# A change to a kernel

A Trainium2 kernel in raw Bass. Each change is traced through the code before it is run; then its result is given, and at the end why.

## The inputs

From the reference program:

~~~python
D_MODEL = 1024
BATCH = 1
SEQ = 512
DEPTH = 1
PLE_DIM = 256
M_HEADS = 4
M_HEAD_DIM = 128
M_WIDTH = M_HEADS * M_HEAD_DIM
M_CONV = 4
M_CHUNK = 64
DA_HEADS = 4
DA_HEAD_DIM = 64
DA_V_DIM = 2 * DA_HEAD_DIM
DA_QK_WIDTH = DA_HEADS * 2 * DA_HEAD_DIM
DA_WIDTH = DA_HEADS * DA_V_DIM
Q_BLOCK = 128
REL_BUCKETS = 32
REL_MAX_DIST = 128
D_FF = 2816
FFN_CONV = 3
N_BRANCHES = 2
EPS = 1e-6
NEG_BIG = -1e30
SPLITS = (M_WIDTH, M_WIDTH, M_WIDTH, M_WIDTH, M_HEADS, M_HEADS,
          DA_QK_WIDTH, DA_QK_WIDTH, DA_WIDTH, N_BRANCHES * D_MODEL)
IN_COLS = sum(SPLITS)
_first_inputs = first_inputs
DEPTH_2 = 2
N_MIXERS = 3
BLOCK = 128
NORM_EPS = 1e-6
SB_HEADS = 16
SB_HEAD_DIM = 64
SB_WIDTH = SB_HEADS * SB_HEAD_DIM
MLA_HEADS = 8
MLA_NOPE_DIM = 128
MLA_ROPE_DIM = 64
MLA_QK_DIM = MLA_NOPE_DIM + MLA_ROPE_DIM
MLA_V_DIM = 128
MLA_Q_RANK = 256
MLA_KV_RANK = 128
MLA_WIDTH = MLA_HEADS * MLA_V_DIM
ROPE_THETA = 10000.0
SWA_HEADS = 16
SWA_KV_HEADS = 4
SWA_HEAD_DIM = 64
H_A = 8
def setup_inputs(seed=0):
    out = dict(first_inputs(seed))
    for name, value in second_inputs(seed + 1).items():
        if name != "x":
            out[name + "_2"] = value
    for name, value in third_inputs(seed + 2).items():
        if name != "x":
            out[name + "_3"] = value
    return out
def setup_inputs(seed=0):
    import zlib
    import numpy as np
    out = dict(_drawn_inputs(seed))
    spreads = {}
    factors = {'m_conv_b': 7.518,
     'norm_ple_g': 8.0,
     'l0_norm_2': 8.0,
     'l1_norm_2': 8.0,
     'l1_q_a_norm_2': 8.0,
     'l1_kv_a_norm_2': 8.0,
     'l1_q_head_norm_2': 8.0,
     'l1_k_head_norm_2': 8.0,
     'norm_post_g_3': 23.424,
     'b_ada_3': 8.0,
     'norm_pre_g_3': 8.0,
     'sgu_ln_g_3': 6.527,
     'sgu_ln_b_3': 6.444,
     'sgu_b_3': 6.519,
     'fox_b_f_3': 3.939,
     'gnorm_a_g_3': 5.737,
     'gnorm_b_g_3': 5.94}
    for name, (base, spread) in spreads.items():
        noise = np.random.default_rng([zlib.crc32(name.encode()), seed]).standard_normal(out[name].shape)
        drawn = base * np.exp(spread * noise) if base else spread * noise
        out[name] = __import__('jax').numpy.asarray(drawn.astype(out[name].dtype))
    for name, factor in factors.items():
        out[name] = (out[name] * factor).astype(out[name].dtype)
    return out
~~~

## The kernel

This version passes the check below. Parts that the changes do not touch are left out, as marked.

~~~python
from contextlib import ExitStack
import numpy as np
import concourse.bass as bass
from concourse import mybir
F32 = mybir.dt.float32
F32R = mybir.dt.float32r
ALU = mybir.AluOpType
ACT = mybir.ActivationFunctionType
AX = mybir.AxisListType
P = 128
S = 512
D = 1024
DT = D // P
NQ = S // P
# ... lines 15 to 18 left out
M_HEADS, M_W, M_CONV = 4, 512, 4
DA_HEADS, DA_W, DA_D = 4, 512, 64
# ... lines 21 to 24 left out
MLA_HEADS, MLA_ROPE = 8, 64
# ... lines 26 to 28 left out
EPS = 1e-6
NEG = -1e30
NREL = P + S
BLK = [S - P * i for i in range(NQ)]
OFF = [0, 512, 896, 1152]
ZOFF = [0, 512, 1024, 896]
STRIPS = sum(BLK)
NADA = 36
PCOLS = dict(
# ... lines 38 to 40 left out
    eps=1, eps2=1, eps_da=1, rel=4)
CCOLS = dict(ident=128, ones=128, tri=128, nots=128, neg=128, flip=128, causal=128, trig=512)
NCONR = 768
def offsets(cols):
    at, out = 0, {}
# ... lines 46 to 50 left out
COFF, NCON = offsets(CCOLS)
G_IF, G_OG, G_VM, G_MQK = 0, 1, 3, 5
G_VD, G_DQK = 9, 11
# ... lines 54 to 60 left out
G_FFN2 = G_OUT3 + 4
G_FF = G_FFN2 + 3 * CH
G_U, G_VG, G_FV, G_FQK, G_OUT4 = (G_FF + 1, G_FF + 4), G_FF + 2, G_FF + 5, G_FF + 7, G_FF + 11
FOX_TILES = FOX_HEADS * NQ
# ... lines 65 to 70 stand in the diff
ARENA_N = 17472
def build(nc, x_in, p_in, par_in, con_in, hot_in, rows_in, sguw_in, w_in, ada_in, rel_tmp, out, stage):
    with ExitStack() as ctx:
        def sb(name, shape, dt=F32):
            return ctx.enter_context(nc.sbuf_tensor(name, shape, dt))
        sems = {}
        def sem(name):
            if name not in sems:
                sems[name] = ctx.enter_context(nc.semaphore(name))
            return sems[name]
        X = sb("X", [P, DT, S])
        HH = sb("HH", [P, DT, S], F32R)
        HL = sb("HL", [P, DT, S], F32R)
        YH = sb("YH", [P, DT, S], F32R)
        YL = sb("YL", [P, DT, S], F32R)
# ... lines 86 to 89 left out
        CON = sb("CON", [P, NCON])
# ... lines 91 to 94 left out
        COLS = sb("COLS", [P, 64])
        SHIFT = sb("SHIFT", [P, 48], F32R)
        ARENA = sb("ARENA", [P, ARENA_N])
        PS = ctx.enter_context(nc.psum_tensor("PS", [P, 8, S], F32))
        PSF = PS[:, :, :].rearrange("p b n -> p (b n)")
        def par(name, i=0, rows=slice(0, P)):
            return PAR[rows, bass.ds(POFF[name] + i, 1)]
        def con(name):
            return CON[:, COFF[name]:COFF[name] + CCOLS[name]]
        IDENT, ONES, CAUSAL, NEGM = (con(n) for n in ("ident", "ones", "causal", "neg"))
# ... lines 105 to 107 left out
        LAT = 5
        def pick(h, k):
            return CON[0:k, COFF["ident"] + h:COFF["ident"] + h + 1].to_broadcast([k, P])
        class Carve:
            def __init__(self, at=0):
                self.at = at
            def __call__(self, n):
                piece = ARENA[:, self.at:self.at + n]
                self.at += n
                assert self.at <= ARENA_N, self.at
                return piece
            def tiles(self, k, n=S):
                return self(k * n).rearrange("p (k n) -> p k n", k=k)
        a = Carve(ARENA_N - 10 * S)
        ACC2, FIRST, SQ, ACC1, NT, NRS = a(S), a(S), a.tiles(3), a(S), a.tiles(3), a(S)
# ... lines 123 to 136 stand in the diff
        a = Carve()
        CV, GE, GT = a.tiles(4), a.tiles(2), a.tiles(2)
        ada_at = a.at
        a = Carve(ada_at + 3 * 2048)
        PIN = a.tiles(2)
        a = Carve(14 * S)
        ADA = [a(2048) for _ in range(3)]
        CROW = a(D)
        CROWP = PSF[:, 4 * S:4 * S + D]
        ACC = ARENA[:, ada_at:ada_at + DT * S].rearrange("p (k n) -> p k n", k=DT)
# ... lines 147 to 161 left out
        LNB, SGW, SGB = a.tiles(2), a(1024).rearrange("p (h i) -> p h i", h=8), a(512).rearrange("p (q i) -> p q i", q=4)
# ... lines 163 to 169 left out
        def psb(b, rows=slice(0, P)):
            return PS[rows, b, :]
        @block.sync
        def _(sp):
# ... lines 174 to 177 left out
            sp.dma_start(CON[:, :], con_in).then_inc(sem("con_dma"), 16)
            sp.dma_start(WT[1][:, :], w_in[1]).then_inc(sem("w_dma1"), 16)
            def panel(g, s):
                sp.wait_ge(sem("w_lo"), g - 1)
                sp.dma_start(WT[s][:, :], w_in[bass.ds(g, 1)].rearrange("a p n -> (a p) n")).then_inc(sem(f"w_dma{s}"), 16)
# ... lines 183 to 200 left out
            def ada(aidx, s, first=False):
                if not first:
                    sp.wait_ge(sem("ada_used"), aidx - 2)
                sp.dma_start(ADA[s], ada_in[bass.ds(aidx, 1)].rearrange("a p n -> (a p) n")).then_inc(sem(f"ada_dma{s}"), 16)
# ... lines 205 to 222 left out
        def _(pool):
            def low(g, s, width=PANEL):
                pool.wait_ge(sem("w_hi"), g + 1)
                for c in range(0, width, PANEL // 4):
                    e = slice(c, c + PANEL // 4)
# ... lines 228 to 230 left out
            with pool.Fori(0, (n_panels - 1) // 2) as i:
                low(2 * i + 1, 1)
                low(2 * i + 2, 0)
            if n_panels % 2 == 0:
# ... lines 235 to 246 stand in the diff
            def take():
                t = tiles[0]
                tiles[0] += 1
                b = t % 2
                if t >= 2:
                    pe.wait_ge(sem(f"a_free{b}"), t // 2)
                return b
            def exact3(o, w, r, first, last):
                i0 = nc.tensor.matmul(o, w[0], r[0], start=first, stop=False, skip_group_check=True)
                nc.tensor.matmul(o, w[0], r[1], start=False, stop=False, skip_group_check=True)
                i2 = nc.tensor.matmul(o, w[1], r[0], start=False, stop=last, skip_group_check=True)
                return i0, i2
            def wtile(s, kt, ncol, k, c0, c1, base=0):
                w = lambda t: t[s][:, base + k * ncol + c0:base + k * ncol + c1]
                return w(WH), w(WL)
            def used(g, i0):
                if not (isinstance(g, int) and g == 0):
                    i0.then_inc(sem("w_used"), 1)
            def feature_tiles(g, s, kt, ncol, rh, rl, cols, base=0, first_of_panel=True, bank=None, done="a_done"):
                for j, c in enumerate(cols):
                    b = take() if bank is None else bank(j)
                    for k in range(kt):
                        if kt == DT:
                            h_tile(k)
                        i0, i2 = exact3(psb(b), wtile(s, kt, ncol, k, c, c + P, base), (rh(k), rl(k)), k == 0, k == kt - 1)
                        if first_of_panel and j == 0 and k == 0:
                            used(g, i0)
                    i2.then_inc(sem(done), 1)
            def token_tiles(g, s, kt, ncol, width, nt):
                per = S // width
                for t0 in range(0, NQ, per):
                    for c in range(0, ncol, width):
                        b = take()
                        for q in range(per):
                            tok = slice(P * (t0 + q), P * (t0 + q + 1))
                            for k in range(kt):
                                h_tile(k)
                                i0, i2 = exact3(PS[:, b, q * width:(q + 1) * width], (nt[0][:, k, tok], nt[1][:, k, tok]),
# ... lines 285 to 287 left out
                        i2.then_inc(sem("a_done"), 1)
            h_hi, h_lo = (lambda k: HH[:, k, :]), (lambda k: HL[:, k, :])
            y_hi, y_lo = (lambda k: YH[:, k, :]), (lambda k: YL[:, k, :])
            def square(k):
                pe.wait_ge(sem("sq_ready"), n["sq"] + k + 1)
# ... lines 293 to 311 left out
            def raw_tile(g, c, b, src=(HH, HL), ncol=256, opens=False, sums=None, last=False, shift=None):
# ... lines 313 to 320 left out
                for k in range(DT):
                    h_tile(k)
                    w = wtile(s, DT, ncol, k, c, c + P)
                    i0 = nc.tensor.matmul(psb(b), w[0], src[0][:, k, :], start=k == 0, stop=False, skip_group_check=True)
                    i1 = nc.tensor.matmul(psb(b), w[0], src[1][:, k, :], start=False, stop=False, skip_group_check=True)
                    i2 = nc.tensor.matmul(psb(b), w[1], src[0][:, k, :], start=False, stop=k == DT - 1, skip_group_check=True)
# ... lines 327 to 330 left out
                    if sums == "tiles":
# ... lines 332 to 334 left out
                i2.then_inc(sem("a_done"), 1)
# ... lines 336 to 345 left out
            def panel_h(g):
                open_panel(g)
                feature_tiles(g, g % 2, 8, 256, h_hi, h_lo, (0, P))
            def v_panel(g):
                open_panel(g)
                token_tiles(g, g % 2, 8, 256, 256, (HH, HL))
            def out_gemm(g0, src, ready):
                for g in range(g0, g0 + 4):
                    open_panel(g)
                    for c in (0, P):
                        b = take()
                        for k in range(DT):
                            if g == g0 and c == 0:
                                pe.wait_ge(sem(ready), k + 1)
                            i0, i2 = exact3(psb(b), wtile(g % 2, 8, 256, k, c, c + P), (src[0][:, k, :], src[1][:, k, :]), k == 0, k == DT - 1)
                            if c == 0 and k == 0:
                                used(g, i0)
                        i2.then_inc(sem("a_done"), 1)
            fresh_h()
            open_panel(G_IF)
# ... lines 366 to 368 left out
            panel_h(G_OG + 1)
            for g in (G_VM, G_VM + 1):
                v_panel(g)
            pe.wait_ge(sem("hot_dma"), 16)
# ... lines 373 to 426 stand in the diff
                h, i = (v + 1) // NQ + 1, (v + 1) % NQ
                if h >= DA_HEADS:
                    return
                g = G_DQK + h
                for step in range(DA_STEPS[i], DA_STEPS[i + 1]):
                    c, k = divmod(step, DT)
                    if step == 0:
                        open_panel(g)
                    if k == 0:
                        dq["b"] = take()
                    i0, i2 = exact3(psb(dq["b"]), wtile(g % 2, 8, 256, k, P * c, P * c + P), (h_hi(k), h_lo(k)), k == 0, k == DT - 1)
                    if step == 0:
                        used(g, i0)
                    if k == DT - 1:
                        i2.then_inc(sem("a_done"), 1)
            def da_score(v):
# ... lines 443 to 447 left out
                for c in range(2):
                    r = slice(64 * c, 64 * c + 64)
                    m = nc.tensor.matmul(PS[:, b + c, 0:w], QB_[r, h % 2, P * j:w], KB_[r, h % 2, 0:w], start=True, stop=False,
                                         skip_group_check=True)
                pe.wait_ge(sem("dbias_ready"), h + 1)
                o = 512 * (h % 2) + 384 - P * j
                for c in range(2):
                    for part in (LBH, LBL):
                        m = nc.tensor.matmul(PS[:, b + c, 0:w], FLIP_R, part[:, o:o + w], start=False, stop=part is LBL,
                                             skip_group_check=True)
# ... lines 458 to 468 left out
            def da_squares(h):
                b = take()
                pe.wait_ge(sem("dsq_ready"), h + 1)
                nc.tensor.matmul(psb(b), ONES, SQB_, start=True, stop=True).then_inc(sem("a_done"), 1)
# ... lines 473 to 527 left out
                        i2.then_inc(sem("a_done"), 1)
# ... lines 529 to 607 left out
                    i2.then_inc(sem("a_done"), 1)
# ... lines 609 to 625 left out
                m.then_inc(sem("a_done"), 1)
# ... lines 627 to 637 left out
                        i2.then_inc(sem("a_done"), 1)
# ... lines 639 to 655 left out
                m.then_inc(sem("a_done"), 1)
# ... lines 657 to 662 left out
                m.then_inc(sem("a_done"), 1)
# ... lines 664 to 722 left out
            raw_tile(G_FF, 0, take(), ncol=P, opens=True, sums="tiles", shift=(1, SHIFT_BANKS[0]))
# ... lines 724 to 742 left out
                m.then_inc(sem("a_done"), 1)
            fq = dict(b=0)
            def fox_panel(v):
# ... lines 746 to 749 left out
                for step in range(FOX_STEPS[i], FOX_STEPS[i + 1]):
# ... lines 751 to 755 left out
                    i0, i2 = exact3(psb(fq["b"]), wtile(g % 2, 8, 256, k, P * c, P * c + P), (h_hi(k), h_lo(k)), k == 0, k == DT - 1)
# ... lines 757 to 759 left out
                        i2.then_inc(sem("a_done"), 1)
# ... lines 761 to 792 left out
            for v in range(FOX_TILES):
# ... lines 794 to 797 left out
                if v == 6:
                    gate_sums(0, range(4), take()).then_inc(sem("a_done"), 1)
                pe.wait_ge(sem("pn_ready"), n["att"] + v + 1)
                pe.wait_ge(sem("pt_ready"), n["att"] + v - 1)
# ... lines 802 to 809 left out
            gate_sums(1, (3,), b).then_inc(sem("a_done"), 1)
            g = open_panel(G_OUT4)
            ba, bb = take(), take()
            for ks in (range(4), range(4, DT)):
                for c, b in ((0, ba), (P, bb)):
                    for k in ks:
                        pe.wait_ge(sem("gy_ready"), k + 1)
                        i0, i2 = exact3(psb(b), wtile(g % 2, 8, 256, k, c, c + P), (y_hi(k), y_lo(k)), k == 0, k == DT - 1)
                        if c == 0 and k == 0:
                            used(g, i0)
                    if k == DT - 1:
                        i2.then_inc(sem("a_done"), 1)
            for g in range(G_OUT4 + 1, G_OUT4 + 4):
                open_panel(g)
                feature_tiles(g, g % 2, 8, 256, y_hi, y_lo, (0, P))
            norm_sum(two_parts=True)
            ffn(G_FFN3, sums="tiles", shift=2)
# ... lines 827 to 838 stand in the diff
                act.wait_ge(sem(f"w_dma{s}"), 16 * (g // 2 + 1))
                if g >= 2:
                    act.wait_ge(sem("w_used"), g - 1)
                nc.scalar.copy(WH[s][:, 0:width], WT[s][:, 0:width]).then_inc(sem("w_hi"), 1)
            def next_panel(g):
                if g + 1 < n_panels:
                    high(g + 1, (g + 1) % 2)
            def take():
                t = tiles[0]
                tiles[0] += 1
                act.wait_ge(sem("a_done"), t + 1)
                return t % 2
            def skip(k):
                tiles[0] += k
            def free(i, b):
                i.then_inc(sem(f"a_free{b}"), 1)
# ... lines 855 to 859 left out
            def square(src, k):
                if k >= 4:
                    act.wait_ge(sem("sq_acc"), n["acc"] + k - 3)
                f(SQ[:, (k - 1) % 3, :] if k else ACC1, src[:, k, :], ACT.Square).then_inc(sem("sq_ready"), 1)
# ... lines 864 to 872 left out
            def raw(gain, k0=0, k1=DT, dst=HH):
                for k in range(k0, k1):
                    fresh(k)
                    f(dst[:, k, :], X[:, k, :], ACT.Copy, scale=gain(k)).then_inc(sem("hh_ready"), 1)
                    square(X, k)
            def raw_after_post(gain, meanwhile):
                for k in range(DT):
                    fresh(k)
                    f(HH[:, k, :], X[:, k, :], ACT.Copy, scale=gain(k)).then_inc(sem("hh_ready"), 1)
                    f(SQP[:, k, :], X[:, k, :], ACT.Square).then_inc(sem("sq_ready"), 1)
# ... lines 883 to 887 left out
            def root():
                act.wait_ge(sem("ms_ready"), n["ms"])
                f(NRS, psb(3), ACT.Sqrt, scale=1.0 / D, bias=par("eps")).then_inc(sem("root_ready"), 1)
# ... lines 891 to 902 left out
                            act.wait_ge(sem("a_done"), last + 1)
# ... lines 904 to 922 left out
            def v_panel(g, dst, c0):
                next_panel(g)
                for q in range(2):
                    b = take()
                    free(nc.scalar.copy(dst[:, 2 * q:2 * q + 2, c0:c0 + 256], PS[:, b, :].rearrange("p (t n) -> p t n", t=2)), b)
# ... lines 928 to 943 left out
            def og_last():
                b = take_raw()
                free(f(OG[:, 1, :], psb(b), ACT.Sigmoid), b)
                next_panel(G_OG + 1)
            normalise(last=2, meanwhile=og_last)
            act.wait_ge(sem("az_ready"), 1)
            act.dma_start(HOT[0:33, 0:NREL], hot_in).then_inc(sem("hot_dma"), 16)
            f(LROW[4][0:4, :], LROW[4][0:4, :], ACT.Exp, scale=-1.0)
            act.drain()
            f(LROW[4][0:4, :], LROW[4][0:4, :], ACT.Ln, bias=1.0).then_inc(sem("lf_ready"), 1)
            for q in range(2):
# ... lines 955 to 997 stand in the diff
                next_panel(g)
                for dst, sc in ((Q, scale), (K, 1.0)):
                    b = take()
                    f(dst[:, w % 2, :], psb(b), ACT.Copy, scale=sc).then_inc(sem(f"a_free{b}"), 1)
                act.drain().then_inc(sem(name), 2)
            def da_root(h):
                b = take()
                c = (1.0 - LAM_INIT) ** 2
                free(f(RSB_, psb(b), ACT.Sqrt, scale=1.0 / (P * c), bias=par("eps_da")), b)
                act.drain().then_inc(sem("drs_ready"), 1)
            def da_square(h):
                act.wait_ge(sem("dh_ready"), h + 1)
                f(SQB_, HB_[:, h % 2, :], ACT.Square).then_inc(sem("dsq_ready"), 1)
# ... lines 1011 to 1023 left out
            def da_exp(v):
# ... lines 1025 to 1027 left out
                for c in range(2):
                    f(SS[:, p + c, 0:w], PS[:, 2 + p + c, 0:w], ACT.Exp, bias=COLS[:, 16 + p + c:17 + p + c],
                      accum_out=COLS[:, p + c:p + c + 1]).then_inc(sem("dp_ready"), 1)
# ... lines 1031 to 1094 left out
                            act.wait_ge(sem("a_done"), t0 + 4 * c + q + 1)
# ... lines 1096 to 1173 left out
            f(FIRST, psb(3), ACT.Sqrt, scale=1.0 / D, bias=par("eps")).then_inc(sem("first_ready"), 1)
# ... lines 1175 to 1234 left out
            free(f(RQ, psb(b), ACT.Sqrt, scale=1.0 / Q_RANK, bias=par("eps")), b)
            b = take()
            free(f(RK, psb(b), ACT.Sqrt, scale=1.0 / KV_RANK, bias=par("eps")), b)
# ... lines 1238 to 1322 left out
            f(STAT[:, 40:44], STAT[:, 40:44], ACT.Sqrt, bias=par("eps")).then_inc(sem("lr_ready"), 1)
# ... lines 1324 to 1338 left out
            def fox_exp(v):
                j = v % NQ
                act.wait_ge(sem("nm_ready"), n["att"] + v + 1)
                act.wait_ge(sem("ptr_ready"), n["att"] + v - 1)
                f(PB_[:, v % 2, 0:P * (j + 1)], PS[:, 2 + v % 2, 0:P * (j + 1)], ACT.Exp, scale=FOX_D ** -0.5,
                  bias=COLS[:, 16 + j:17 + j], accum_out=COLS[:, j:j + 1]).then_inc(sem("pe_exp"), 1)
            def gate_square(q, k, src):
                f(GSQ[:, 4 * q + k, :], src[:, k, :], ACT.Square).then_inc(sem("gsq_ready"), 1)
            def gate_root(q):
                b = take()
                free(f(LNB[:, q, :], psb(b), ACT.Sqrt, scale=1.0 / 512, bias=par("eps")), b)
# ... lines 1350 to 1353 left out
            for v in range(FOX_TILES):
# ... lines 1355 to 1367 left out
                act.wait_ge(sem("ptr_ready"), n["att"] + v + 1)
                nc.scalar.copy(PT_[:, v % 2, 0:P * (j + 1)], PS[:, 4 + v % 2, 0:P * (j + 1)]).then_inc(sem("pt_ready"), 1)
# ... lines 1370 to 1372 left out
            for k in range(4):
                act.wait_ge(sem("gn_ready"), k + 1)
                nc.scalar.copy(YH[:, 4 + k, :], YB[:, k, :]).then_inc(sem("gh_ready"), 1)
            for q in range(4):
                next_panel(G_OUT4 + q)
                skip(2)
# ... lines 1379 to 1382 left out
            settle(DT - 2)
            root()
            raw_after_post(lambda k: MOD[:, 56 + k:57 + k], lambda: high(G_FFN3 + 1, (G_FFN3 + 1) % 2))
            ffn(G_FFN3, False, lambda k: MOD[:, 48 + k:49 + k], opened=True)
# ... lines 1387 to 1399 stand in the diff
                dve.wait_ge(sem("a_done"), t + 1)
                return t % 2
            def skip(k):
                tiles[0] += k
            def free(i, b):
                i.then_inc(sem(f"a_free{b}"), 1)
            def root():
                n["root"] += 1
                dve.wait_ge(sem("root_ready"), n["root"])
# ... lines 1409 to 1416 left out
            def raw_lo(k, gain, dst=(HH, HL)):
                dve.wait_ge(sem("hh_ready"), n["hh"] + k + 1)
                stt(out=dst[1][:, k, :], in0=X[:, k, :], scalar=gain(k), in1=dst[0][:, k, :].bitcast(F32),
                    op0=ALU.mult, op1=ALU.subtract).then_inc(sem("h_ready"), 1)
            def accumulate(k):
                dve.wait_ge(sem("sq_ready"), n["sq"] + k + 1)
                if k:
                    tt(ACC1, ACC1, SQ[:, (k - 1) % 3, :], ALU.add).then_inc(sem("sq_acc"), 1)
            def normalise(gain, shift=None, meanwhile=None):
                for k in range(DT + 2):
# ... lines 1427 to 1431 left out
                    if k >= 2:
                        j = k - 2
                        dve.wait_ge(sem("hh_ready"), n["hh"] + j + 1)
                        hh = HH[:, j, :].bitcast(F32)
# ... lines 1436 to 1445 left out
            def split(src, k, done=None):
                nc.vector.tensor_copy(YH[:, k, :], src)
                dve.drain()
                i = tt(YL[:, k, :], src, YH[:, k, :].bitcast(F32), ALU.subtract)
                if done:
                    i.then_inc(sem(done), 1)
# ... lines 1452 to 1460 left out
            def add_out(gain, dst=(HH, HL), meanwhile=None):
# ... lines 1462 to 1470 left out
                trail(DT - 1, gain, dst)
            def conv(dst, b, taps, bias, w):
                ts(dst, psb(b), w(taps - 1), bias, ALU.mult, ALU.add)
                for d in range(1, taps):
                    dve.drain()
                    i = stt(out=dst[:, d:S], in0=PS[:, b, 0:S - d], scalar=w(taps - 1 - d), in1=dst[:, d:S], op0=ALU.mult, op1=ALU.add)
# ... lines 1477 to 1482 stand in the diff
                dve.drain()
                trail(k, mix)
            root()
            z, az, li = LROW[0][0:4, :], LROW[4][0:4, :], LROW[5][0:4, :]
# ... lines 1487 to 1489 left out
            free(ts(li, PS[0:4, b, :], par("b_i", 0, slice(0, 4)), None, ALU.add), b)
# ... lines 1491 to 1493 left out
            nc.vector.tensor_copy(CONR[:, :], CON[:, 0:NCONR]).then_inc(sem("conr_ready"), 1)
# ... lines 1495 to 1507 left out
            tt(u, li, cum, ALU.subtract).then_inc(sem("u_ready"), 1)
# ... lines 1509 to 1511 left out
            nc.vector.tensor_tensor_scan(li, u, z, 0.0, ALU.max, ALU.max)
            dve.drain()
            ts(nm, li, -1.0, None, ALU.mult)
            dve.drain()
# ... lines 1516 to 1574 stand in the diff
            dve.drain()
            for q in range(2):
                nc.vector.tensor_reduce(COLS[:, 25 + q:26 + q], TB_[:, 64 * q:64 * q + 64], AX.X, ALU.add)
            dve.drain().then_inc(sem("lams_ready"), 1)
            dve.wait_ge(sem("lame_ready"), 1)
            tt(COLS[:, 24:25], COLS[:, 26:27], COLS[:, 25:26], ALU.subtract)
            dve.drain()
            ts(COLS[:, 24:25], COLS[:, 24:25], -LAM_INIT, None, ALU.add)
            skip(4 + 2)
            dve.wait_ge(sem("bt_dma"), 16)
# ... lines 1585 to 1592 left out
            def da_out(h):
                dve.wait_ge(sem("do_ready"), h + 1)
                nc.vector.tensor_copy(HB_[:, h % 2, :], psb(7)).then_inc(sem("dh_ready"), 1)
            def da_bias(h):
# ... lines 1597 to 1599 left out
                tt(LBL[:, part], BT[:, h, :], LBH[:, part].bitcast(F32), ALU.subtract).then_inc(sem("dbias_ready"), 1)
            def da_softmax(v):
# ... lines 1602 to 1606 left out
                ts(COLS[:, 16 + p:18 + p], COLS[:, 20 + p:22 + p], -1.0, None, ALU.mult).then_inc(sem("dnm_ready"), 1)
# ... lines 1608 to 1616 left out
                stt(out=AJ[:, j % 2, 0:w], in0=SS[:, p + 1, 0:w], scalar=r1, in1=AJ[:, j % 2, 0:w],
                    op0=ALU.mult, op1=ALU.add).then_inc(sem("aj_ready"), 1)
# ... lines 1619 to 1648 left out
            for jp in range(4):
# ... lines 1650 to 1654 left out
                for j in range(2):
                    dst = MIX[:, 2 * jp + j, :]
# ... lines 1657 to 1691 left out
                    dve.wait_ge(sem("a_done"), t0 + q + 1)
# ... lines 1693 to 1700 left out
                            dve.wait_ge(sem("a_done"), t0 + 4 * c + q + 1)
# ... lines 1702 to 1712 left out
                            dve.wait_ge(sem("a_done"), t0 + 4 * c + 2 + q + 1)
# ... lines 1714 to 2123 left out
    q0, k0, v0, o0, i0, f0, dq, dk, dv, ga = np.cumsum([0, 512, 512, 512, 512, 4, 4, 512, 512, 512])
# ... lines 2125 to 2206 left out
    half = MLA_ROPE // 2
# ... lines 2208 to 2248 left out
    rel_tmp = nc.dram_tensor("rel_rows", (DA_HEADS, NREL), F32).ap()
# ... lines 2250 to 2253 left out
~~~

## The check

Each version is built for the chip and then run in the instruction-level simulator with its race detector on. The run must end, and the outputs must be finite and agree with the reference within bounds. A version can fail by a data race, a semaphore race, a deadlock, NaN or inf, wrong values, a read of memory that it has not written, or a refusal by the build. The simulator fills memory that was never written with NaN and refuses most reads of bytes that still belong to an earlier tile.

## Change 1, to the kernel above

~~~diff
--- before.py
+++ after.py
@@ -65,6 +65,7 @@
 DA_TILES = DA_HEADS * NQ
 DA_STEPS = (0, 5, 10, 16, 16)
 SHIFT_BANKS = (2, 6, 7)
+M_V = P + 1
 FOX_STEPS = (0, 3, 6, 8, 10, 12, 14, 16)
 G_FFN3 = G_OUT4 + 4
 NPANEL = G_FFN3 + 3 * CH
@@ -123,14 +124,23 @@
         SQ2 = ARENA[:, 10240:10240 + 2 * S].rearrange("p (k n) -> p k n", k=2)
         SQP = ARENA[:, 8704:8704 + 8 * S].rearrange("p (k n) -> p k n", k=8)
         a = Carve()
-        VM, OG, QB, KB = a.tiles(NQ, M_W), a.tiles(4), a.tiles(2), a.tiles(2)
-        AMB, ARG, CQ, HB = a(STRIPS), a(STRIPS), a.tiles(2), a.tiles(2)
-        SQB, EGB, RSB, TB = a(S), a(S), a(S), a(S)
-        LROW = [a(S) for _ in range(5)] + [ARG[:, 0:S]]
+        VM = a(NQ * M_HEADS * M_V).rearrange("p (e h n) -> p e h n", e=NQ, h=M_HEADS)
+        OG, QB, KB = a.tiles(4), a.tiles(2), a.tiles(2)
+        AMB, ARG, CQ = a(STRIPS), [a(STRIPS) for _ in range(2)], a.tiles(2)
+        NUM = a(M_HEADS * NQ * M_V).rearrange("p (h t n) -> p h t n", h=M_HEADS, t=NQ)
+        lrow_at = a.at
+        LROW = [a(S) for _ in range(5)] + [ARG[0][:, 0:S]]
+        SQJ = LROW[4]
+        MCOL = ARENA[:, ARENA_N - 64:ARENA_N].rearrange("p (c n) -> p c n", c=4)
         a = Carve()
-        VD, BT, QB_, KB_ = a.tiles(NQ, DA_W), a.tiles(4), a.tiles(2), a.tiles(2)
-        SS, AJ, AT, HB_ = a.tiles(4), a.tiles(2), a.tiles(2), a.tiles(2)
-        SQB_, RSB_, TB_ = a(S), a(S), a(S)
+        AJ, AT = a.tiles(2), a.tiles(2)
+        a = Carve(NQ * M_HEADS * M_V + 4 * S)
+        BT, QB_, KB_, SS = a.tiles(4), a.tiles(2), a.tiles(2), a.tiles(4)
+        SQB_ = a(S)
+        a = Carve(lrow_at)
+        VD, RSB_ = a.tiles(NQ, DA_W), a(S)
+        a = Carve(ARENA_N - 1600)
+        HB_, TB_ = a.tiles(2), a(S)
         HOT = ARENA[:, ARENA_N - 1600:ARENA_N - 1600 + 2 * NREL]
         a = Carve()
         GS, MIX, MT = a.tiles(4), a.tiles(8), a.tiles(2)
@@ -235,12 +245,8 @@
                 low(n_panels - 1, 1)
         @block.tensor
         def _(pe):
-            n = dict(phase=0, sq=0, acc=0, h=0, pending=False)
+            n = dict(sq=0, acc=0, h=0, pending=False)
             tiles = [0]
-            def end_phase():
-                n["phase"] += 1
-                pe.drain().then_inc(sem("phase_end"), 1)
-                pe.wait_ge(sem("phase_end"), 3 * n["phase"])
             def open_panel(g):
                 pe.wait_ge(sem("w_lo"), g + 1)
                 return g
@@ -373,54 +379,76 @@
             for a0, a1, b in ((0, 512, 2), (512, NREL, 3)):
                 m = nc.tensor.matmul(PS[0:4, b, 0:a1 - a0], PAR[0:33, POFF["rel"]:POFF["rel"] + 4], HOT[0:33, a0:a1], start=True, stop=True)
             m.then_inc(sem("rel_mm"), 1)
-            pe.wait_ge(sem("u_ready"), 1)
+            pe.wait_ge(sem("u_ready"), 2)
             for i in range(NQ):
-                m = nc.tensor.matmul(PS[:, 7, 4 * i:4 * i + 4], LROW[1][0:4, P * i:P * (i + 1)], CON[0:4, COFF["ident"]:COFF["ident"] + 4],
-                                     start=True, stop=True)
+                for r, o in ((1, 0), (3, 16)):
+                    m = nc.tensor.matmul(PS[:, 7, o + 4 * i:o + 4 * i + 4], LROW[r][0:4, P * i:P * (i + 1)], CON[0:4, COFF["ident"]:COFF["ident"] + 4],
+                                         start=True, stop=True, skip_group_check=True)
             m.then_inc(sem("ucol_mm"), 1)
-            panel_h(G_MQK)
-            pe.wait_ge(sem("u_ready"), 2)
+            def m_tile(h, q):
+                g = G_MQK + h
+                if q == 0:
+                    open_panel(g)
+                feature_tiles(g, g % 2, 8, 256, h_hi, h_lo, (P * q,), first_of_panel=q == 0)
             pe.wait_ge(sem("relrow_ready"), 1)
-            for h in range(M_HEADS):
-                q, k_ = QB[:, h % 2, :], KB[:, h % 2, :]
+            def m_max(h):
                 if h:
                     pe.wait_ge(sem("arg_ready"), NQ * h)
                 nc.tensor.matmul(psb(2), pick(h, 4), LROW[2][0:4, :], start=True, stop=True).then_inc(sem("mb_ready"), 1)
-                pe.wait_ge(sem("ucol_ready"), 1)
-                if h >= 2:
-                    pe.wait_ge(sem("mrs_ready"), h - 1)
-                nc.tensor.matmul(psb(7), pick(h, 4), LROW[3][0:4, :], start=True, stop=True).then_inc(sem("eg_mm"), 1)
+            def m_score(h):
                 pe.wait_ge(sem("mqk_ready"), 2 * (h + 1))
-                for i in range(NQ + 1):
-                    if i == 2:
-                        if h < M_HEADS - 1:
-                            panel_h(G_MQK + h + 1)
-                        if h:
-                            pe.wait_ge(sem("msq_ready"), h)
-                            pe.wait_ge(sem("eg_ready"), h + 1)
-                            nc.tensor.matmul(psb(7), ONES, SQB, start=True, stop=True).then_inc(sem("mms"), 1)
-                    if i < NQ:
-                        u = NQ * h + i
-                        if u >= 2:
-                            pe.wait_ge(sem("am_ready"), u - 1)
-                        nc.tensor.matmul(PS[:, 3 + i % 2, 0:BLK[i]], k_[:, P * i:P * (i + 1)], q[:, P * i:S],
-                                         start=True, stop=True).then_inc(sem("sc_ready"), 1)
-                    if i == 1:
-                        continue
-                    for e in ((0, 1) if i == 2 else (i - 1,) if i else ()):
-                        pe.wait_ge(sem("am_ready"), NQ * h + e + 1)
-                        if e == 0 and h:
-                            pe.wait_ge(sem("mh_ready"), h)
-                        am = AMB[:, OFF[e]:OFF[e] + BLK[e]]
-                        nc.tensor.matmul(PS[:, 5, P * e:S], VM[:, e, P * h:P * (h + 1)], am, start=e == 0, stop=e == NQ - 1,
-                                         skip_group_check=True)
-                        m = nc.tensor.matmul(PS[:, 6, P * e:S], ONES, am, start=e == 0, stop=e == NQ - 1, skip_group_check=True)
+                for i in range(NQ):
+                    u = NQ * h + i
+                    if u >= 2:
+                        pe.wait_ge(sem("am_ready"), u - 1)
+                    nc.tensor.matmul(PS[:, 3 + i % 2, 0:BLK[i]], KB[:, h % 2, P * i:P * (i + 1)], QB[:, h % 2, P * i:S],
+                                     start=True, stop=True).then_inc(sem("sc_ready"), 1)
+            def m_values(h):
+                if h:
+                    pe.wait_ge(sem("num_ready"), h)
+                for t in range(NQ):
+                    pe.wait_ge(sem("am_ready"), NQ * h + t + 1)
+                    for e in range(t + 1):
+                        o = OFF[e] + P * (t - e)
+                        m = nc.tensor.matmul(PS[:, 5 + t // 2, M_V * (t % 2):M_V * (t % 2) + M_V], AMB[:, o:o + P], VM[:, e, h, :],
+                                             start=e == 0, stop=e == t, skip_group_check=True)
                 m.then_inc(sem("nd_ready"), 1)
-            pe.wait_ge(sem("msq_ready"), M_HEADS)
-            nc.tensor.matmul(psb(7), ONES, SQB, start=True, stop=True).then_inc(sem("mms"), 1)
-            end_phase()
-            for g in (G_VD, G_VD + 1):
-                v_panel(g)
+            def vd_tile(q, half):
+                g = G_VD + q
+                if half == 0:
+                    open_panel(g)
+                b = take()
+                for t in range(2):
+                    tok = slice(P * (2 * half + t), P * (2 * half + t + 1))
+                    for k in range(DT):
+                        i0, i2 = exact3(PS[:, b, 256 * t:256 * t + 256], (HH[:, k, tok], HL[:, k, tok]), wtile(g % 2, 8, 256, k, 0, 256),
+                                        k == 0, k == DT - 1)
+                        if half == 0 and t == 0 and k == 0:
+                            used(g, i0)
+                i2.then_inc(sem("a_done"), 1)
+            m_tile(0, 0)
+            m_tile(0, 1)
+            m_max(0)
+            m_tile(1, 0)
+            for h in range(M_HEADS):
+                m_score(h)
+                if h + 1 < M_HEADS:
+                    m_max(h + 1)
+                    m_tile(h + 1, 1)
+                else:
+                    vd_tile(0, 1)
+                m_values(h)
+                if h + 2 < M_HEADS:
+                    m_tile(h + 2, 0)
+                elif h + 2 == M_HEADS:
+                    vd_tile(0, 0)
+            vd_tile(1, 0)
+            for h in range(M_HEADS):
+                pe.wait_ge(sem("scaled_ready"), h + 1)
+                for t in range(NQ):
+                    m = nc.tensor.transpose(PS[:, 4 + h, P * t:P * (t + 1)], NUM[:, h, t, 0:P], IDENT)
+                m.then_inc(sem("mt_ready"), 1)
+            vd_tile(1, 1)
             panel_h(G_DQK)
             dq = dict(b=0)
             def da_panel(v):
@@ -827,12 +855,8 @@
             norm_sum(two_parts=True)
         @block.scalar
         def _(act):
-            n = dict(phase=0, nt=0, ms=0, acc=0, ru=0, rr=0, att=0, x=0)
+            n = dict(nt=0, ms=0, acc=0, ru=0, rr=0, att=0, x=0)
             tiles = [0]
-            def end_phase():
-                n["phase"] += 1
-                act.drain().then_inc(sem("phase_end"), 1)
-                act.wait_ge(sem("phase_end"), 3 * n["phase"])
             def f(o, i, fn, **kw):
                 return nc.scalar.activation(o, i, fn, **kw)
             def high(g, s, width=PANEL):
@@ -955,43 +979,61 @@
                 b = take()
                 free(f(OG[:, 2 + q, :], psb(b), ACT.Sigmoid), b)
             for q in range(2):
-                v_panel(G_VM + q, VM, 256 * q)
+                next_panel(G_VM + q)
+                for e in range(2):
+                    b = take()
+                    free(nc.scalar.copy(VM[:, 2 * e:2 * e + 2, 2 * q:2 * q + 2, 0:P], PS[:, b, :].rearrange("p (t h n) -> p t h n", t=2, h=2)), b)
             act.wait_ge(sem("relrow_ready"), 1)
             act.dma_start(rel_tmp, HOT[0:4, NREL:2 * NREL]).then_inc(sem("rel_out"), 16)
             act.wait_ge(sem("ucol_mm"), 1)
-            nc.scalar.copy(COLS[:, 32:48], PS[:, 7, 0:16]).then_inc(sem("ucol_ready"), 1)
+            nc.scalar.copy(COLS[:, 32:48], PS[:, 7, 0:16])
+            f(MCOL[:, 0, :].rearrange("p (h t) -> p t h", t=NQ), PS[:, 7, 16:32].rearrange("p (t h) -> p t h", t=NQ), ACT.Exp)
+            act.drain().then_inc(sem("ucol_ready"), 1)
+            skip(2 * M_HEADS)
+            def m_silu(h, q):
+                act.wait_ge(sem("mcv_ready"), 2 * h + q + 1)
+                f((QB, KB)[q][:, h % 2, :], CQ[:, q, :], ACT.Silu).then_inc(sem("mqk_ready"), 1)
+            def m_exp(h):
+                for i in range(NQ):
+                    e = ARG[h % 2][:, OFF[i]:OFF[i] + BLK[i]]
+                    act.wait_ge(sem("arg_ready"), NQ * h + i + 1)
+                    f(e, e, ACT.Exp).then_inc(sem("dm_ready"), 1)
+            def m_num(h):
+                act.wait_ge(sem("nd_ready"), h + 1)
+                nc.scalar.copy(NUM[:, h, :, :].rearrange("p (c t) n -> p c (t n)", c=2), PS[:, 5:7, 0:2 * M_V]).then_inc(sem("num_ready"), 1)
+                act.drain()
+                for t in range(NQ):
+                    f(SQJ[:, P * t:P * (t + 1)], NUM[:, h, t, 0:P], ACT.Square, accum_out=MCOL[:, 1, NQ * h + t:NQ * h + t + 1])
+            def vd_copy(q, half):
+                b = take()
+                free(nc.scalar.copy(VD[:, 2 * half:2 * half + 2, 256 * q:256 * q + 256], PS[:, b, :].rearrange("p (t n) -> p t n", t=2)), b)
             next_panel(G_MQK)
-            skip(2)
-            def silus(h):
-                for q, dst in ((0, QB), (1, KB)):
-                    act.wait_ge(sem("mcv_ready"), 2 * h + q + 1)
-                    f(dst[:, h % 2, :], CQ[:, q, :], ACT.Silu).then_inc(sem("mqk_ready"), 1)
-            def m_root():
-                act.wait_ge(sem("mms"), n.setdefault("mms", 0) + 1)
-                n["mms"] += 1
-                f(RSB, psb(7), ACT.Sqrt, scale=1.0 / P, bias=par("eps")).then_inc(sem("mrs_ready"), 1)
-            silus(0)
+            m_silu(0, 0)
+            m_silu(0, 1)
+            m_exp(0)
+            next_panel(G_MQK + 1)
+            m_silu(1, 0)
             for h in range(M_HEADS):
-                act.wait_ge(sem("eg_mm"), h + 1)
-                f(EGB, psb(7), ACT.Exp).then_inc(sem("eg_ready"), 1)
-                for i in range(NQ):
-                    act.wait_ge(sem("arg_ready"), NQ * h + i + 1)
-                    f(ARG[:, OFF[i]:OFF[i] + BLK[i]], ARG[:, OFF[i]:OFF[i] + BLK[i]], ACT.Exp).then_inc(sem("dm_ready"), 1)
-                if h < M_HEADS - 1:
-                    next_panel(G_MQK + h + 1)
-                    skip(2)
-                if h:
-                    m_root()
-                if h < M_HEADS - 1:
-                    silus(h + 1)
-                act.wait_ge(sem("mh_ready"), h + 1)
-                f(SQB, HB[:, h % 2, :], ACT.Square).then_inc(sem("msq_ready"), 1)
-            m_root()
-            end_phase()
-            act.wait_ge(sem("rel_out"), 16)
-            act.dma_start(BT, bass.AP(rel_tmp.tensor, 1, [[1, P], [NREL, DA_HEADS], [1, S]])).then_inc(sem("bt_dma"), 16)
-            for q in range(2):
-                v_panel(G_VD + q, VD, 256 * q)
+                if h + 1 < M_HEADS:
+                    m_exp(h + 1)
+                    m_silu(h + 1, 1)
+                else:
+                    vd_copy(0, 1)
+                    act.wait_ge(sem("rel_out"), 16)
+                    act.dma_start(BT, bass.AP(rel_tmp.tensor, 1, [[1, P], [NREL, DA_HEADS], [1, S]])).then_inc(sem("bt_dma"), 16)
+                m_num(h)
+                if h + 2 < M_HEADS:
+                    next_panel(G_MQK + h + 2)
+                    m_silu(h + 2, 0)
+                elif h + 2 == M_HEADS:
+                    next_panel(G_VD)
+                    vd_copy(0, 0)
+            act.drain().then_inc(sem("msq_ready"), 1)
+            next_panel(G_VD + 1)
+            act.wait_ge(sem("mden_ready"), 1)
+            f(MCOL[:, 3, :], MCOL[:, 3, :], ACT.Sqrt, scale=1.0 / P).then_inc(sem("mrs_ready"), 1)
+            for half in range(2):
+                vd_copy(1, half)
             act.wait_ge(sem("lams_ready"), 1)
             f(COLS[:, 25:27], COLS[:, 25:27], ACT.Exp).then_inc(sem("lame_ready"), 1)
             def qk_copy(g, Q, K, w, name, scale=1.0):
@@ -1387,13 +1429,9 @@
             root()
         @block.vector
         def _(dve):
-            n = dict(phase=0, root=0, hh=0, sq=0, att=0)
+            n = dict(root=0, hh=0, sq=0, att=0)
             tiles = [0]
             ts, tt, stt = nc.vector.tensor_scalar, nc.vector.tensor_tensor, nc.vector.scalar_tensor_tensor
-            def end_phase():
-                n["phase"] += 1
-                dve.drain().then_inc(sem("phase_end"), 1)
-                dve.wait_ge(sem("phase_end"), 3 * n["phase"])
             def take():
                 t = tiles[0]
                 tiles[0] += 1
@@ -1477,6 +1515,7 @@
                 return i
             def log_sigmoid_begin(z, az, name):
                 stt(out=az, in0=z, scalar=-1.0, in1=z, op0=ALU.mult, op1=ALU.max).then_inc(sem(name), 1)
+            nc.vector.memset(VM[:, :, :, P:P + 1], 1.0)
             dve.wait_ge(sem("par_dma"), 16)
             mix = lambda k: par("norm_mix", k)
             for k in range(DT):
@@ -1516,59 +1555,75 @@
             tt(negm, nm, cum, ALU.subtract)
             dve.drain().then_inc(sem("u_ready"), 1)
             skip(2 + 4)
-            def m_conv(h):
-                for q in range(2):
-                    b = take()
-                    k = 4 * q + h
-                    if h:
-                        dve.wait_ge(sem("mqk_ready"), 2 * (h - 1) + q + 1)
-                    i = conv(CQ[:, q, :], b, M_CONV, par("conv_b", k), lambda j: par("conv_w", 8 * j + k))
-                    free(i, b)
-                    dve.drain().then_inc(sem("mcv_ready"), 1)
-            def m_finish(h):
-                dve.wait_ge(sem("mrs_ready"), h + 1)
-                nc.vector.reciprocal(RSB, RSB)
-                dve.drain()
-                stt(out=TB, in0=HB[:, h % 2, :], scalar=par("m_norm", h), in1=RSB, op0=ALU.mult, op1=ALU.mult)
-                dve.drain()
-                tt(TB, TB, OG[:, h, :], ALU.mult)
-                dve.drain()
-                split(TB, h)
-                dve.drain().then_inc(sem("mfin"), 1)
+            def m_conv(h, q):
+                b = take()
+                k = 4 * q + h
+                if h:
+                    dve.wait_ge(sem("mqk_ready"), 2 * (h - 1) + q + 1)
+                i = conv(CQ[:, q, :], b, M_CONV, par("conv_b", k), lambda j: par("conv_w", 8 * j + k))
+                free(i, b)
+                dve.drain().then_inc(sem("mcv_ready"), 1)
+            def m_arg(h):
+                dve.wait_ge(sem("mb_ready"), h + 1)
+                for i in range(NQ):
+                    ts(ARG[h % 2][:, OFF[i]:OFF[i] + BLK[i]], PS[:, 2, P * i:S], COLS[:, 32 + 4 * i + h:33 + 4 * i + h], 0.0,
+                       ALU.add, ALU.min).then_inc(sem("arg_ready"), 1)
+            def m_weights(h):
+                for i in range(NQ):
+                    o = OFF[i]
+                    dve.wait_ge(sem("dm_ready"), NQ * h + i + 1)
+                    tt(ARG[h % 2][:, o:o + P], ARG[h % 2][:, o:o + P], CAUSAL, ALU.mult)
+                    dve.wait_ge(sem("sc_ready"), NQ * h + i + 1)
+                    if h and i == 0:
+                        dve.wait_ge(sem("nd_ready"), h)
+                    dve.drain()
+                    stt(out=AMB[:, o:o + BLK[i]], in0=PS[:, 3 + i % 2, 0:BLK[i]], scalar=float(P) ** -0.5, in1=ARG[h % 2][:, o:o + BLK[i]],
+                        op0=ALU.mult, op1=ALU.mult).then_inc(sem("am_ready"), 1)
             dve.wait_ge(sem("rel_mm"), 1)
             nc.vector.tensor_copy(HOT[0:4, NREL:NREL + S], PS[0:4, 2, :])
             nc.vector.tensor_copy(HOT[0:4, NREL + S:2 * NREL], PS[0:4, 3, 0:P])
             dve.drain().then_inc(sem("relrow_ready"), 1)
-            m_conv(0)
+            m_conv(0, 0)
+            m_conv(0, 1)
             dve.wait_ge(sem("ucol_ready"), 1)
+            m_arg(0)
+            m_conv(1, 0)
             for h in range(M_HEADS):
-                dve.wait_ge(sem("mb_ready"), h + 1)
-                for i in range(NQ):
-                    ts(ARG[:, OFF[i]:OFF[i] + BLK[i]], PS[:, 2, P * i:S], COLS[:, 32 + 4 * i + h:33 + 4 * i + h], 0.0,
-                       ALU.add, ALU.min).then_inc(sem("arg_ready"), 1)
-                for i in range(NQ):
-                    o = OFF[i]
-                    dve.wait_ge(sem("dm_ready"), NQ * h + i + 1)
-                    tt(ARG[:, o:o + P], ARG[:, o:o + P], CAUSAL, ALU.mult)
-                    dve.wait_ge(sem("sc_ready"), NQ * h + i + 1)
+                m_weights(h)
+                if h + 1 < M_HEADS:
                     dve.drain()
-                    stt(out=AMB[:, o:o + BLK[i]], in0=PS[:, 3 + i % 2, 0:BLK[i]], scalar=float(P) ** -0.5, in1=ARG[:, o:o + BLK[i]],
-                        op0=ALU.mult, op1=ALU.mult).then_inc(sem("am_ready"), 1)
-                if h < M_HEADS - 1:
-                    m_conv(h + 1)
-                if h:
-                    m_finish(h - 1)
-                dve.wait_ge(sem("nd_ready"), h + 1)
-                dve.wait_ge(sem("eg_ready"), h + 1)
-                stt(out=EGB, in0=psb(6), scalar=-1.0, in1=EGB, op0=ALU.mult, op1=ALU.max)
-                dve.drain()
-                tt(EGB, psb(6), EGB, ALU.max)
-                dve.drain()
-                nc.vector.reciprocal(EGB, EGB)
-                dve.drain()
-                tt(HB[:, h % 2, :], psb(5), EGB, ALU.mult).then_inc(sem("mh_ready"), 1)
-            m_finish(M_HEADS - 1)
-            end_phase()
+                    m_arg(h + 1)
+                    m_conv(h + 1, 1)
+                if h + 2 < M_HEADS:
+                    m_conv(h + 2, 0)
+            dve.wait_ge(sem("msq_ready"), 1)
+            eg, msq, den, scl = (MCOL[:, c, :] for c in range(4))
+            nq = NUM[:, :, :, P:P + 1].rearrange("p h t n -> p (h t n)")
+            stt(out=den, in0=nq, scalar=-1.0, in1=nq, op0=ALU.mult, op1=ALU.max)
+            dve.drain()
+            tt(den, den, eg, ALU.max)
+            dve.drain()
+            ts(den, den, 1e18, None, ALU.min)
+            dve.drain()
+            tt(scl, den, den, ALU.mult)
+            dve.drain()
+            stt(out=scl, in0=scl, scalar=EPS * P, in1=msq, op0=ALU.mult, op1=ALU.add)
+            dve.drain().then_inc(sem("mden_ready"), 1)
+            dve.wait_ge(sem("mrs_ready"), 1)
+            nc.vector.reciprocal(scl, scl)
+            dve.drain()
+            for h in range(M_HEADS):
+                for t in range(NQ):
+                    c = NQ * h + t
+                    i = ts(NUM[:, h, t, 0:P], NUM[:, h, t, 0:P], scl[:, c:c + 1], None, ALU.mult)
+                i.then_inc(sem("scaled_ready"), 1)
+            for h in range(M_HEADS):
+                dve.wait_ge(sem("mt_ready"), h + 1)
+                stt(out=OG[:, h, :], in0=PS[:, 4 + h, :], scalar=par("m_norm", h), in1=OG[:, h, :], op0=ALU.mult, op1=ALU.mult)
+                dve.drain()
+                split(OG[:, h, :], h)
+            dve.drain()
+            dve.wait_ge(sem("rel_out"), 16)
             lam = POFF["lam"]
             for q in range(2):
                 tt(TB_[:, 64 * q:64 * q + 64], PAR[:, lam + 128 * q:lam + 128 * q + 64], PAR[:, lam + 128 * q + 64:lam + 128 * q + 128], ALU.mult)
~~~

### Trace

1. The hunks, in order:
   - Constant `M_V = 129`.
   - Arena recarved: VM gains a 129th column per head, ARG is doubled, NUM, SQJ and MCOL are new, and the DA buffers move.
   - `end_phase` is removed on PE, ACT and DVE.
   - PE: a second set of `ucol` matmuls, `m_tile`, `m_max`, `m_score`, `m_values`, `vd_tile`, and transposes into banks 4 to 7.
   - ACT: a VM copy with a hole, Exp into MCOL, `m_num`, `vd_copy`, one Sqrt.
   - DVE: a memset of VM's ones column, reordered convolutions, `m_arg`, `m_weights`, and a column normaliser.

2. Arena columns. VM is 0–2064, OG to 4112, QB to 5136, KB to 6160, AMB to 7440, ARG[0] to 8720, ARG[1] to 10000, CQ to 11024, NUM to 13088, and LROW[0..4] to 15648. HOT is 15872–17152 and MCOL 17408–17472. Nothing that lives together overlaps. In the DA set, BT is 4112–6160, QB_ to 7184, KB_ to 8208, SS to 10256, SQB_ to 10768; VD is 13088–15136, RSB_ to 15648, HB_ 15872–16896, TB_ to 17408. All stay inside 17472.

3. Does LROW[4] (15136–15648) now hit NT[0] (15424–15936), used by the first normalisation? The load of HOT already covers NT and part of NRS and waits only for `az_ready`, which the write of `az` increments. The DVE reads of NT must therefore precede that write for the earlier version to be race-free. The exact lines are left out. MCOL lies on NRS, but ACT writes it after `ucol_mm`, behind `u_ready` 2, which is later still.

4. The ones column. `nc.vector.memset(VM[:, :, :, P:P + 1], 1.0)` runs first on DVE; ACT writes only `0:P`. PE reads 129 columns after `am_ready`, a much later DVE increment. The column is written, and ordered.

5. `pe.wait_ge(sem("u_ready"), 2)` now precedes the transposes of LROW[1] and LROW[3]. DVE reaches its second increment through scans with no printed wait on PE. Bank 7 receives columns 0–31 from single matmuls, so clearing written bits loses nothing. The Exp maps PS column 16+4t+h to MCOL column 4h+t, the order used by NUM and by `accum_out`.

6. Does the tile count agree? PE issues (0,0), (0,1), (1,0), (1,1), (2,0), (2,1), (3,0), (3,1), then four vd tiles. DVE takes eight in that order, then `skip(4 + 2)`. ACT skips `2 * M_HEADS` = 8, then takes four. Each a_free bank alternates correctly, because a tile is written only after its predecessor in that bank is freed.

7. Panels. Panel G_MQK+h is opened by `m_tile(h, 0)`, with `used` at that tile only. ACT prepares G_MQK+1 before the first silu, +2 before the loop, +3 at h=0, G_VD at h=1, G_VD+1 at h=2, and G_DQK after the loop. Each `high(g)` wants w_used g−1, supplied by a tile that PE issues without needing that panel. For G_DQK it is 10, given by `vd_tile(1, 0)`, which comes before PE's `scaled_ready` waits.

8. The loop by hand. At h=0, scores 0 and 1 go at once; scores 2 and 3 wait for am_ready 1 and 2. DVE has dm_ready from `m_exp(0)`. `m_max(1)` wants arg_ready 4, already given by `m_arg(0)`. DVE then does `m_arg(1)` and convolution (1,1); PE does values(0) and tile (2,0); ACT does exp(1), silu(1,1) and num(0). At h=1, the AMB overwrite waits nd_ready 1. At h=3, PE does scores, vd(0,1), values(3), vd(1,0); ACT copies vd(0,1), issues BT, then waits nd_ready 4. No cycle remains.

9. Buffer reuse. Silu(h+2,0) overwrites QB[h%2] after `m_num(h)`, so the scores of h are finished. Silu(h+1,1) overwrites KB after `m_num(h-1)`. ARG[(h+1)%2] was last read on DVE by weights(h−1), with a drain between. Values(h) wait for num_ready h before banks 5 and 6 are rewritten.

10. Values. t=0 and t=1 share bank 5, at columns 0–128 and 129–257. Does `start` at t=1 damage t=0? The Trainium skill, on PSUM, says that the bits are cleared but not the data. Group t=0 is already complete, so its sum stands. For t=3, e=2 the weights are AMB[1024:1152], the second block of strip 2, as required. For t=3, e=3 they are 1152–1280.

11. ACT copies banks 5 and 6, 258 columns each, into NUM[h]; its (t n) dimensions merge since 129 follows 129. A drain separates the squares. The Trainium skill, on VectorE, warns that the same engine does not protect read after write; this drain, and those along the den chain, serve that need.

12. Arithmetic. The old output is num/den divided by the root of its mean square plus eps. That equals num / sqrt((Σnum² + eps·P·den²)/P), which is the stt, the Sqrt with scale 1/P, and the reciprocal. The cap of 1e18 keeps den² at 1e36, inside fp32. Merging `h t n` for `nq` has steps 516, 129 and a size-1 dimension; the (h t) part is uniform. Handling of the size-1 step is the builder's and not shown.

13. Transposes go to banks 4–7. Bank 4 was last read by DVE, banks 5 and 6 by ACT before msq_ready, and bank 7 by ACT before ucol_ready; `scaled_ready` follows all of these. The result is [feature, token], matching OG and the per-partition `m_norm`.

14. With the barrier gone, can DA writes reach banks 4–7 while DVE still reads them? `da_exp` reads 2+p+c, which suggests banks 2 and 3 for v=0; the definition of p is left out. The first score then waits `dbias_ready` 1, which DVE issues after all the splits. Later PE work follows that wait.

15. Other overlays without the barrier. VD[0:2] lies on LROW[0..1] and VD[2:4] on LROW[2..3]; PE read LROW[2] last in `m_max(3)`, before vd(0,0). BT over QB/KB is issued after vd(0,1), which follows score(3). TB_ over HOT waits rel_out 16. QB_, KB_ and SS follow tiles that PE issues after the transposes.

16. The `mfin` increment is removed. No printed line waits on it; the DA output lines are left out, so a waiter there cannot be judged.

17. Weighing: no printed fault remains. The riskiest new access is PE's rewriting of banks 4–7, which `scaled_ready` closes before and `dbias_ready` after. Left-out lines and the `nq` view are the residual doubt. The forecast is a pass.

Verdict before the run: it passes the check (chance of passing: 75 in 100).

### Result

The version passed the check. It also gave the right result on a Trainium2 chip.

## Why change 1 passed

A near version failed with a data race:

~~~text
PsumBankConflict: PSUM bank conflict (core 0): PE WRITE(PS) and the earlier DVE READ(PS) both use PSUM bank 2, partitions 0-31, and nothing orders them: the earlier instruction is DVE instruction #51 and engine PE is only synchronized with DVE instructions through #50.
Prior Instruction I-11534 : DVE TensorCopy wait:S[rel_mm]>=1 out=[dt.float32@ARENA_set+16512:[[17472, 4], [1, 512]]] in=[dt.float32@PS_set+1024:[[4096, 4], [1, 512]]] 
[cut]
~~~

From that version to this one:

~~~diff
--- before.py
+++ after.py
@@ -131,5 +131,5 @@
         lrow_at = a.at
         LROW = [a(S) for _ in range(5)] + [ARG[0][:, 0:S]]
-        SQJ = a(P)
+        SQJ = LROW[4]
         MCOL = ARENA[:, ARENA_N - 64:ARENA_N].rearrange("p (c n) -> p c n", c=4)
         a = Carve()
@@ -391,4 +391,5 @@
                     open_panel(g)
                 feature_tiles(g, g % 2, 8, 256, h_hi, h_lo, (P * q,), first_of_panel=q == 0)
+            pe.wait_ge(sem("relrow_ready"), 1)
             def m_max(h):
                 if h:
@@ -1003,5 +1004,5 @@
                 act.drain()
                 for t in range(NQ):
-                    f(SQJ, NUM[:, h, t, 0:P], ACT.Square, accum_out=MCOL[:, 1, NQ * h + t:NQ * h + t + 1])
+                    f(SQJ[:, P * t:P * (t + 1)], NUM[:, h, t, 0:P], ACT.Square, accum_out=MCOL[:, 1, NQ * h + t:NQ * h + t + 1])
             def vd_copy(q, half):
                 b = take()
~~~

The easiest place to break is PSUM bank 2. After `rel_mm`, DVE copies the relative rows out: `nc.vector.tensor_copy(HOT[0:4, NREL:NREL + S], PS[0:4, 2, :])`. PE's next writer of that bank is `m_max(0)`, into `psb(2)`. PE issues two `m_tile` calls in between, but their `take` waits are for `a_free` of tiles that ACT frees after the VM copies, so they say nothing about this DVE copy. What orders the pair is `pe.wait_ge(sem("relrow_ready"), 1)`, executed before the first `m_tile`; DVE increments it on a drain after both copies.

The near version lacks that line. Its message names DVE TensorCopy #51, reading bank 2 after `rel_mm`, and says PE is synchronized with DVE only through #50. The PE write carries no id; it is likely `m_max(0)`. The wait also stands in the kernel before the change, where it protected the same copy. Later heads are covered by `arg_ready`, NQ * h. Bank 3, also copied, is covered by `mqk_ready`, which follows `mcv_ready` on DVE.

The rule comes from the message, and the Trainium skill's PSUM page agrees: two engines on one bank and quadrant must be ordered, reads included. The SQJ edits do not bear on this message.

The trace in hindsight. The forecast was right, but no step examined the bank 2 copy or `relrow_ready`; step 17 ranked banks 4–7 as riskiest. Steps 6 to 10 soundly close the tile counts, panels, buffer reuse and value sums.

Step 3 is false: "The load of HOT already covers NT and part of NRS". The load is `HOT[0:33, 0:NREL]`, columns 15872–16512; NT is 15424–16960 and NRS starts at 16960, so it covers part of NT and none of NRS.

Step 14 rested on a guess about p and on left-out calls of `da_bias`; its matmuls of Q and K also precede the `dbias_ready` wait. Steps 3 and 16 rested on left-out lines. The pass settles, for the check, the `nq` view, `mfin` and these orders.

To carry over. When a change reorders PE work around a small side result in a PSUM bank, find the other engine's read of that bank and the wait that puts it before the next matmul there, and check that this wait is still executed first.
